# A change to a kernel

A Trainium2 kernel in raw Bass. Each change is traced through the code before it is run; then its result is given, and at the end why.

## The inputs

From the reference program:

~~~python
D_MODEL = 1024
BATCH = 1
SEQ = 1024
DEPTH = 1
M_WIDTH = D_MODEL // 2
M_HEADS = 4
M_HEAD_DIM = M_WIDTH // M_HEADS
M_CHUNK = 64
M_CONV = 4
N_WIDTH = D_MODEL - M_WIDTH
N_HEADS = 8
N_KV_GROUPS = 2
N_HEAD_DIM = N_WIDTH // N_HEADS
KV_WIDTH = N_KV_GROUPS * N_HEAD_DIM
CMP_BLOCK = 32
CMP_STRIDE = 16
CMP_HIDDEN = 2 * N_HEAD_DIM
SLC_BLOCK = 64
SLC_TOPK = 16
WINDOW = 512
NSA_Q_BLOCK = 32
ROPE_THETA = 10000.0
MOE_GROUPS = 4
EXPERTS_PER_GROUP = 8
N_EXPERTS = MOE_GROUPS * EXPERTS_PER_GROUP
TOP_K_IN_GROUP = 2
EXPERT_FF = D_MODEL // 2
MOE_ROW_BLOCK = 128
RMS_EPS = 1e-6
IN_WIDTHS = (M_WIDTH, M_WIDTH, M_WIDTH, M_WIDTH, M_HEADS, M_HEADS, N_WIDTH, KV_WIDTH, KV_WIDTH, KV_WIDTH, KV_WIDTH, KV_WIDTH, KV_WIDTH, 3 * N_HEADS)
IN_WIDTH = sum(IN_WIDTHS)
kernel_name = 'hybrid_mlstm_nsa_hmoe_block'
~~~

The reference program's inputs, by name, type and shape:

~~~text
x: float32 [1, 1024, 1024]
c: float32 [1, 1024]
positions: int32 [1, 1024]
ada_w: float32 [1, 1024, 6144]
ada_b: float32 [1, 6144]
norm_mix_pre: float32 [1, 1024]
norm_mix_post: float32 [1, 1024]
norm_ffn_pre: float32 [1, 1024]
norm_ffn_post: float32 [1, 1024]
w_in: float32 [1, 1024, 3360]
mlstm_conv_w: float32 [1, 4, 1024]
mlstm_gate_b: float32 [1, 8]
mlstm_head_norm: float32 [1, 512]
cmp_pe_k: float32 [1, 32, 64]
cmp_w1_k: float32 [1, 2048, 128]
cmp_w2_k: float32 [1, 128, 64]
cmp_pe_v: float32 [1, 32, 64]
cmp_w1_v: float32 [1, 2048, 128]
cmp_w2_v: float32 [1, 128, 64]
w_out: float32 [1, 1024, 1024]
router_grp_w: float32 [1, 1024, 4]
router_grp_b: float32 [1, 4]
router_exp_w: float32 [1, 1024, 32]
router_exp_b: float32 [1, 32]
expert_w1: float32 [1, 32, 1024, 512]
expert_w3: float32 [1, 32, 1024, 512]
expert_w2: float32 [1, 32, 512, 1024]
~~~

## The kernel

This version passes the check below. Parts that the changes do not touch are left out, as marked.

~~~python
from contextlib import ExitStack
import numpy as np
import concourse.bass as bass
from concourse import mybir
F32 = mybir.dt.float32
I32 = mybir.dt.int32
BF16 = mybir.dt.bfloat16
ALU = mybir.AluOpType
ACT = mybir.ActivationFunctionType
AX = mybir.AxisListType
P = 128
S = D = 1024
NT = S // P
KT = D // P
# ... lines 15 to 22 left out
NE = 32
NOV = 24
NB = 57
# ... lines 26 to 30 left out
MKT = 12294
V1 = MKT + 4096
RING2 = V1 + 4128
RING0 = RING2 + 4096
QT = RING0 + 8192
KSL, KWN, KCT = QT + 4096, QT + 5120, QT + 6144
VV = QT + 8224
# ... lines 38 to 54 left out
PINNED = (0, 16, 31)
ORDER = [0, 27, 1, 28, 2, 29, 14, 7, 30, 15, 8, 16, 3, 32, 17, 9, 18, 19, 4, 10, 20, 21, 5, 11, 22, 23, 12, 6, 24, 25, 13, 26, 31]
NQ = len(ORDER)
TWICE = ORDER.index(3)
assert ORDER[TWICE + 1] == NE
CAP_STEPS = (7, 14, 27)
ROUNDS, PER = 3, 8
# ... lines 62 to 65 left out
STEP_ROWS = [rows_of(place) for place in ORDER]
def loaded_for(q):
    return TWICE if q == TWICE + 1 else q
def weight_uses():
    first, last = [], []
# ... lines 71 to 88 left out
OVER_SLOT = [[SLOT_OF[USES[len(LOADS) - NS + 3 * s + j]] for j in range(3)] for s in range(2)]
OVER_FILLS = [[16 * fills[j] for j in slots] for slots in OVER_SLOT]
STORES = [0, 0]
# ... lines 92 to 97 stand in the diff
def job_list():
    jobs = ["vec"] + [("hT", 0, k) for k in range(KT)] + [("adam", 0)] + [("hT", 1, k) for k in range(4)]
    jobs += [("adam", 1)] + [("hT", 1, k) for k in range(4, KT)] + [("adam", 2), ("adam", 3), "ada03"]
    jobs += [("tok", t) for t in range(NT)] + [("kwn", c) for c in range(CH)] + ["gT"]
# ... lines 102 to 115 left out
    n_before = len(jobs)
    jobs += [("yT", t, n) for t in range(2) for n in range(2)] + ["shift"]
    for i in range(PAIRS + 1):
        for t in (2 * i - 2, 2 * i - 1) if i else ():
# ... lines 120 to 129 stand in the diff
def ring_items(d):
    w_in = d["w_in"].rearrange("(k p) n -> p k n", p=P)
# ... lines 132 to 151 left out
def build(nc, d, out):
    JOB, PLACE = job_list()
    ITEMS = ring_items(d)
    with ExitStack() as ctx:
        def sem(name):
            return ctx.enter_context(nc.semaphore(name))
        arena = ctx.enter_context(nc.sbuf_tensor("arena", [P, WORDS], F32))
        ps = ctx.enter_context(nc.psum_tensor("ps", [P, 8, 512], F32))
        def view(at, *shape, parts=P):
            n = int(np.prod(shape))
            v = arena[0:parts, at:at + n]
            if len(shape) == 2:
                v = v.rearrange("p (a b) -> p a b", b=shape[1])
            if len(shape) == 3:
                v = v.rearrange("p (a b c) -> p a b c", b=shape[1], c=shape[2])
            return v
# ... lines 168 to 263 left out
        exp_f, ln_f = sem("exp_f"), sem("ln_f")
        exp_in, exp_out = sem("exp_in"), sem("exp_out")
# ... lines 266 to 272 stand in the diff
        h_den, h_sq, h_sqrt, state_zero = sem("h_den"), sem("h_sq"), sem("h_sqrt"), sem("state_zero")
        small[0], late_end = masks_at, masks_end
        probs = {"s": [[view(S * (4 * g + h), S) for h in range(4)] for g in range(2)],
                 "w": [[view(MKT + 640 * (4 * g + h), 640) for h in range(4)] for g in range(2)]}
# ... lines 277 to 292 left out
        t2 = [view(at_, 512) for at_ in (E0 + 8192, MKT + 10702, MKT + 11214, MKT + 11726)]
        t4 = [view(10240 + 512 * k, 512) for k in range(4)]
        logits = view(MKT + 9728, NT, 36)
        def row_of(t):
# ... lines 297 to 311 stand in the diff
        gates2 = tiny(2, NT)
        row_tok = tiny(NB, dt=I32)
        row_f = tiny(NB)
        row_f64, row_f32 = tiny(CAP_STEPS[2] - CAP_STEPS[0]), tiny(NE - CAP_STEPS[2] + CAP_STEPS[1] - CAP_STEPS[0])
        row_64, row_32 = tiny(CAP_STEPS[2] - CAP_STEPS[0], dt=I32), tiny(NE - CAP_STEPS[2] + CAP_STEPS[1] - CAP_STEPS[0], dt=I32)
# ... lines 317 to 350 stand in the diff
        xgT = [view(RING0 + D * (2 + i), KT, P) for i in range(2)]
        yo = [view(RING0 + D * (4 + i), D) for i in range(2)]
        act1 = [view(RING0 + D * 6 + 512 * i, FF) for i in range(2)]
        hid_e = [view(RING0 + D * 7 + 512 * i, FF) for i in range(2)]
# ... lines 355 to 368 left out
        scale_f, shift_f = view(QT + 8192, KT), view(QT + 8200, KT)
# ... lines 370 to 377 left out
        rows_in, router_scaled, x2_half = sem("rows_in"), sem("router_scaled"), sem("x2_half")
        y_sqrt, x2_done = sem("y_sqrt"), sem("x2_done")
# ... lines 380 to 385 stand in the diff
        x2_stored, x2_in = [sem(f"x2_stored{i}") for i in range(2)], [sem(f"x2_in{t}") for t in range(NT)]
        idx_ready = [sem(f"idx_ready{i}") for i in range(2)]
        xg_in = [sem(f"xg_in{i}") for i in range(2)]
        xg_turned, xgT_ready = sem("xg_turned"), sem("xgT_ready")
        up_half, up_done, silu_done, hid_done = sem("up_half"), sem("up_done"), sem("silu_done"), sem("hid_done")
# ... lines 391 to 393 left out
        table_ready = sem("table_ready")
        mod_hop = sem("mod_hop")
        stage_f = sem("stage_f")
        idx_seen, store_seen = sem("idx_seen"), sem("store_seen")
        row_f_ready, parts_in, parts_ready = sem("row_f_ready"), sem("parts_in"), sem("parts_ready")
# ... lines 399 to 409 left out
        def event(*e):
            if e[0] == "scores":
                _, t, kind, h = e
# ... lines 413 to 449 left out
        for i, (t, kind, b) in enumerate(steps):
# ... lines 451 to 453 left out
            first = [n for n in now if after and n[0:2] == after[0:2]]
# ... lines 455 to 473 left out
        def turned_at(k, rows):
            per = 4 if rows > 64 else 8
            return ps[:, k // per, rows * (k % per):rows * (k % per) + rows]
        def bank(name):
            return ps[:, PLACE[name][0], :]
        def claim(eng, name):
            b, n = PLACE[name]
            if n:
                eng.wait_ge(bank_read[b], n)
            return bank(name)
        def ready(eng, name):
            eng.wait_ge(psum_ready, JOB[name] + 1)
            return bank(name)
        def read(ins, name):
            ins.then_inc(bank_read[PLACE[name][0]], 1)
        def was_read(eng, name):
            eng.wait_ge(bank_read[PLACE[name][0]], PLACE[name][1] + 1)
# ... lines 491 to 496 left out
        def end_stage(eng, k):
            eng.drain().then_inc(stage_end[k], 1)
            eng.wait_ge(stage_end[k], 4)
        def chain(eng, step):
            count = [0]
            def link(ins):
                count[0] += 1
                ins.then_inc(step, 1)
                eng.wait_ge(step, count[0])
# ... lines 506 to 511 left out
        def _(sp):
# ... lines 513 to 546 left out
            sp.dma_start(pos_i, d["positions"].broadcast_to([P, S])).then_inc(const_in, 16)
# ... lines 548 to 553 left out
            sp.dma_start(a_old, d_old.rearrange("r a -> a r").broadcast_to([P, 32])).then_inc(decay_in, 16)
            sp.wait_ge(stage_end["C"], 4)
            for i in range(IT_WOUT, IT_WOUT + 2):
                load_ring(i)
            with nc.allow_non_contiguous_dma(reason="two vectors of 1024, once"):
                sp.dma_start(d_mod[0].rearrange("(k p) -> p k", p=P), scale2).then_inc(mod_hop, 16)
                sp.dma_start(d_mod[1].rearrange("(k p) -> p k", p=P), mod[:, 24:32]).then_inc(mod_hop, 16)
                for i in range(2):
                    sp.dma_start(d_mod[2 + i].rearrange("(k p) -> p k", p=P), gm_col[:, i, :]).then_inc(mod_hop, 16)
# ... lines 563 to 565 left out
            sp.dma_start(b_router[:, 0:4], d["router_grp_b"].broadcast_to([P, 4])).then_inc(const_in, 16)
            sp.dma_start(b_router[:, 4:36], d["router_exp_b"].broadcast_to([P, NE])).then_inc(const_in, 16)
            sp.wait_ge(mod_hop, 64)
            sp.dma_start(scale_f, d_mod[0].rearrange("(p k) -> p k", p=P)).then_inc(mod_hop, 16)
            sp.dma_start(shift_f, d_mod[1].rearrange("(p k) -> p k", p=P)).then_inc(mod_hop, 16)
            sp.wait_ge(stage_end["D"], 4)
# ... lines 572 to 580 left out
            def slot_free(use):
# ... lines 582 to 585 left out
                elif n == 3:
                    sp.wait_ge(up_done, q + 1)
                else:
                    sp.wait_ge(down_done, q + 1)
            for i, row in enumerate((gm_row, gf_row)):
                sp.dma_start(row, d_mod[2 + i:3 + i, :].broadcast_to([P, D])).then_inc(rows_in, 16)
# ... lines 592 to 595 left out
            for t in range(NT):
                sp.wait_ge(x2_done, t + 1)
                sp.dma_start(d_x2[t * P:(t + 1) * P, :], xt[t % 2]).then_inc(x2_stored[t % 2], 16)
                sp.wait_ge(xn2_done, t + 1)
                sp.dma_start(d_xn.rearrange("(k s) n -> s k n", k=2)[t * P:(t + 1) * P],
                             xn2[t % 2].unsqueeze(1).broadcast_to([P, 2, D])).then_inc(xn_stored[t % 2], 16)
# ... lines 602 to 616 left out
            load_static(7)
            sp.wait_ge(psum_ready, JOB[("lg", NT - 1)] + 1)
# ... lines 619 to 626 stand in the diff
                e = sp.value_load(expert_at[place:place + 1, 0:1], min_val=0, max_val=NE - 1)
                if v >= NS:
                    slot_free(USES[v - NS])
                load_weight(SLOT_OF[LOADS[v]], n, e)
            def load_over(i, s):
                e = sp.value_load(block_tab[0:1, bass.ds(PER * i + s + 1, 1)], min_val=0, max_val=NE - 1)
                sp.wait_ge(down_done, PER * i + NQ - 3 + s)
                sp.sem_inc(idx_seen, 1)
                sp.wait_ge(up_done, PER * i + NQ - 1 + s)
                sp.sem_inc(idx_seen, 1)
                load_weight(OVER_SLOT[s % 2][0], 1, e)
                load_weight(OVER_SLOT[s % 2][1], 3, e)
# ... lines 639 to 644 stand in the diff
                    rest.enter_context(sp.If(PER * i + NE + s < sp_blocks))
                    load_over(i, s)
            sp.wait_ge(up_done, NQ)
# ... lines 648 to 652 left out
            sp.wait_ge(y_stored[NQ % 2], 16 * ((sp_blocks + 1) // 2) + STORES[NQ] - 8 * NE)
            sp.sem_inc(store_seen, 1)
            sp.wait_ge(y_stored[(NQ + 1) % 2], 16 * (sp_blocks // 2) + STORES[NQ + 1] - 8 * NE)
# ... lines 656 to 666 left out
        def _(pool):
# ... lines 668 to 675 left out
            nc.gpsimd.affine_select(out=cmask, in_=cmask, compare_op=ALU.is_ge, fill=NEG, base=-31,
                                    pattern=[[P, NT], [-16, HD]], channel_multiplier=1).then_inc(pool_const, 1)
# ... lines 678 to 695 left out
            for c in range(NT):
                nc.gpsimd.affine_select(out=bc[:, :, c, :], in_=bc[:, :, c, :], compare_op=ALU.is_ge, fill=NEG, base=0,
                                        pattern=[[0, MH], [1, P]], channel_multiplier=-1).then_inc(decay_masked, 1)
# ... lines 699 to 703 left out
            for m in (mask_s[:, S - P:S], mask_w[:, 512:640]):
                nc.gpsimd.affine_select(out=m, in_=m, compare_op=ALU.is_ge, fill=NEG, base=0,
                                        pattern=[[-1, P]], channel_multiplier=1).then_inc(masks_in, 1)
            nc.gpsimd.affine_select(out=mask_w[:, 0:P], in_=mask_w[:, 0:P], compare_op=ALU.is_gt, fill=NEG, base=0,
                                    pattern=[[1, P]], channel_multiplier=-1).then_inc(masks_in, 1)
            end_stage(pool, "C")
            link(nc.gpsimd.memset(ones_sq, 1.0))
# ... lines 711 to 724 stand in the diff
                    w = ring[n][:, k, :]
                    nc.gpsimd.tensor_scalar(w, w, cols[:, 88 + k:89 + k], None, ALU.mult).then_inc(wout_scaled, 1)
            pool.wait_ge(wout_scaled, 8)
            for k in range(4):
                nc.gpsimd.tensor_tensor(t1[k], ring[1][:, k, :], ring[0][:, k, :], ALU.subtract).then_inc(t_ready, 1)
            for k in range(4):
                pool.wait_ge(t_ready, k + 1)
                nc.gpsimd.tensor_tensor(t2[k], ring[1][:, 4 + k, :], t1[k], ALU.subtract).then_inc(t_ready, 1)
            for k in range(4):
                w = ring[1][:, k, :]
                nc.gpsimd.tensor_tensor(w, ring[1][:, 4 + k, :], w, ALU.subtract).then_inc(t_ready, 1)
            end_stage(pool, "D")
            link(nc.gpsimd.memset(ones_b, 1.0))
            pool.wait_ge(s_ready, 4)
# ... lines 739 to 747 stand in the diff
                    pool.wait_ge(xg_turned, q - 1)
                pool.indirect_dma_start(xg[q % 2][0:rows, :], None, d_xn,
                                        bass.IndirectOffsetOnAxis(ap=row_tok[0:rows, place:place + 1], axis=0),
                                        bounds_check=2 * S - 1, oob_is_err=False).then_inc(xg_in[q % 2], 16)
            def scatter_rows(q):
                rows, place, y = STEP_ROWS[q], ORDER[q], yo[q % 2]
                pool.wait_ge(yo_ready, q + 1)
                for width in parts_of(rows):
                    if width == P:
                        to, at_, y = d_y, row_tok[:, place:place + 1], yo[q % 2]
                    elif width == 64:
                        to, y = d_y.rearrange("r (a n) -> (r a) n", a=2), yo[q % 2][:, 0:512]
                        at_ = row_64[:, place - CAP_STEPS[0]:place - CAP_STEPS[0] + 1]
                    else:
                        to, y = d_y.rearrange("r (a n) -> (r a) n", a=4), yo[q % 2][:, 512:768]
                        j = place - CAP_STEPS[0] if rows == 96 else place - CAP_STEPS[2] + CAP_STEPS[1] - CAP_STEPS[0]
# ... lines 764 to 770 stand in the diff
                    gather_rows(q + 3)
                if q == 2:
                    pool.wait_ge(parts_ready, 3)
                scatter_rows(q - 1)
            def gather_over(i, s):
                pool.wait_ge(xg_turned, PER * i + NQ - 1 + s)
                pool.wait_ge(y_stored[(NQ + s) % 2], 8 * PER * i + 16 * (s // 2) + STORES[NQ + s % 2])
                nc.gpsimd.tensor_copy(idx_col[s % 2], row_tok[:, bass.ds(PER * i + NE + 1 + s, 1)]).then_inc(idx_ready[s % 2], 1)
                pool.wait_ge(idx_ready[s % 2], PER // 2 * i + s // 2 + 1)
                pool.sem_inc(idx_seen, 1)
                pool.indirect_dma_start(xg[(NQ + s) % 2], None, d_xn,
                                        bass.IndirectOffsetOnAxis(ap=idx_col[s % 2], axis=0),
                                        bounds_check=2 * S - 1, oob_is_err=False).then_inc(xg_in[(NQ + s) % 2], 16)
            def scatter_over(i, s):
                pool.wait_ge(yo_ready, PER * i + NQ + 1 + s)
                pool.sem_inc(idx_seen, 1)
                pool.indirect_dma_start(d_y, bass.IndirectOffsetOnAxis(ap=idx_col[s % 2], axis=0), yo[(NQ + s) % 2], None,
                                        bounds_check=2 * S - 1, oob_is_err=False).then_inc(y_stored[(NQ + s) % 2], 16)
            pool.wait_ge(table_ready, 1)
# ... lines 790 to 796 left out
        def _(act):
            link = chain(act, act_step)
            was_read(act, "vec")
            nc.scalar.activation(sc_rep, cols[:, 80:88].unsqueeze(2).broadcast_to([P, KT, 32]), ACT.Silu).then_inc(silu_c, 1)
# ... lines 801 to 949 left out
            for e in EVENTS:
                if e[0] == "scores":
                    _, t, kind, h = e
# ... lines 953 to 968 left out
                if e[0] == "out_copy":
                    _, t, kind = e
# ... lines 971 to 974 left out
            act.drain().then_inc(stage_end["D"], 1)
# ... lines 976 to 986 left out
            def keep_first(i):
                act.wait_ge(p_done, product_at(i, 1))
                if i:
                    act.wait_ge(x2_done, 2 * i - 1)
# ... lines 991 to 998 left out
            def square_x(t):
                act.wait_ge(x2_done, t + 1)
# ... lines 1001 to 1031 left out
            square_x(NT - 1)
            e_router(NT - 1)
# ... lines 1034 to 1040 stand in the diff
                    if width == P:
                        last = nc.scalar.activation(act1[s], ps[:, 2, :], ACT.Silu)
                    elif width == 64:
                        last = nc.scalar.activation(act1[s][64:128, :], ps[0:64, 2, :], ACT.Silu)
# ... lines 1045 to 1050 stand in the diff
                for n in range(2):
                    act.dma_start(row_f64[64 * n:64 * n + 64, :], row_f[0:64, CAP_STEPS[0]:CAP_STEPS[2]]).then_inc(parts_in, 16)
                for n in range(4):
# ... lines 1054 to 1060 stand in the diff
            with act.Fori(0, ROUNDS) as i, ExitStack() as rest:
                for s in range(PER):
                    rest.enter_context(act.If(PER * i + NE + s < a_blocks))
                    gated(PER * i + NQ + s, (NQ + s) % 2, P)
            for j, t in enumerate(BY_PRODUCT):
                for k in range(2):
                    nc.scalar.activation(diag_g[:, j, k, :], ident, ACT.Copy, scale=gates2[:, k, t:t + 1]).then_inc(gate_diag, 1)
            act.drain().then_inc(stage_f, 1)
            def scale_first(t):
                act.wait_ge(tile_in[t], 48)
                nc.scalar.activation(y1[t], y1[t], ACT.Copy, scale=gates2[:, 0, t:t + 1]).then_inc(g_scaled, 1)
# ... lines 1072 to 1089 left out
        def _(pe):
            def last_of(ins):
                ins.then_inc(psum_ready, 1)
# ... lines 1093 to 1261 left out
            for e in EVENTS:
                if e[0] == "scores":
                    _, t, kind, h = e
# ... lines 1265 to 1275 left out
                    else:
                        src = kslT if kind == "s" else kwnT
                        first, n = P * key_blocks(t, kind)[0], key_count(t, kind)
# ... lines 1279 to 1286 left out
                if e[0] == "turn":
                    _, t, kind, i = e
# ... lines 1289 to 1305 left out
                if e[0] == "values":
                    _, t, kind, i = e
# ... lines 1308 to 1362 left out
            def e_product(i, m):
# ... lines 1364 to 1367 left out
                if m == 1:
# ... lines 1369 to 1371 left out
                    if i >= 2:
                        pe.wait_ge(x2_done, 2 * (i - 2) + 1)
# ... lines 1374 to 1405 left out
            for i in range(PAIRS + 1):
                if i < PAIRS:
                    e_product(i, 1)
                if i == 0:
                    pe.wait_ge(stage_end["D"], 4)
# ... lines 1411 to 1435 left out
            pe.wait_ge(hots_ready, 1)
            b = claim(pe, "rank")
# ... lines 1438 to 1452 stand in the diff
                    pe.wait_ge(xgT_ready, q)
# ... lines 1454 to 1460 stand in the diff
                        pe.wait_ge(w_in[slots[n]], loaded[n])
                        for k in range(KT):
# ... lines 1463 to 1468 stand in the diff
                for width in parts_of(rows):
                    lo, span = rows - 32 if width == 32 else 0, 512 * width // 64
                    for k in range(KT):
                        for j in range(P // width):
                            n, at_ = span * j // 512, span * j % 512
                            last = nc.tensor.matmul(ps[width * j:width * j + width, 2 if width == 64 else 3, 0:span],
                                                    xgT[s][:, k, lo:lo + width], w_up[slots[n]][:, k, at_:at_ + span],
                                                    start=(k == 0), stop=(k == KT - 1))
                            if k == KT - 1 and at_ + span == 512 and width == parts_of(rows)[-1]:
                                last.then_inc((up_half, up_done)[n], 1)
# ... lines 1479 to 1491 left out
            def f_down(q, s, rows, slot, loaded, first=False):
                pe.wait_ge(hidT_ready, q + 1)
                pe.wait_ge(w_in[slot], loaded)
# ... lines 1495 to 1511 left out
            def place_of(n, q):
# ... lines 1513 to 1519 stand in the diff
            f_turn(0, 0, STEP_ROWS[0], 1, True)
            for q in range(NQ):
# ... lines 1522 to 1528 left out
            def over_block(i, s):
                q, slots, b = PER * i + NQ + s, OVER_SLOT[s % 2], (NQ + s) % 2
                nth = PER // 2 * i + s // 2
                loaded = [16 * nth + 16 + n for n in OVER_FILLS[s % 2]]
# ... lines 1533 to 1536 left out
            pe.wait_ge(table_ready, 1)
# ... lines 1538 to 1552 left out
        def _(dve):
# ... lines 1554 to 1568 left out
            def sum_modulation(i):
# ... lines 1570 to 1575 left out
                for k in range(1, KT):
                    ins = V.scalar_tensor_tensor(to, w[:, k, :], sc_col[:, k:k + 1], to, ALU.mult, ALU.add)
# ... lines 1578 to 1585 left out
            V.tensor_reduce(one_of_32, ident[:, 0::32], AX.X, ALU.add).then_inc(one_ready, 1)
# ... lines 1587 to 1686 left out
            for i, n in enumerate(("mq", "mk")):
                dst = (mqT, mkT)[i]
                for j in range(4):
# ... lines 1690 to 1694 left out
                    for s in range(1, 4):
                        ins = V.scalar_tensor_tensor(dst[:, j, :], conv_raw[:, m % 2, s:s + S], tap(s), dst[:, j, :],
# ... lines 1697 to 1737 left out
            def combine(c):
                n_, inv = num[c % 2], inv_den[:, c % 2, :]
# ... lines 1740 to 1769 left out
            for n_event, e in enumerate(EVENTS):
# ... lines 1771 to 1773 left out
                if e[0] == "scores":
                    _, t, kind, h = e
# ... lines 1776 to 1805 left out
                if e[0] == "out_turn":
# ... lines 1807 to 1815 left out
                    for k in (1, 0):
                        V.tensor_tensor(scaled[k], ps[:, 4 + k, :].rearrange("p (a n) -> p a n", n=HD),
                                        rsum[:, 1 + k, :].unsqueeze(2).broadcast_to([P, 8, HD]), ALU.mult).then_inc(outs_read[k], 1)
# ... lines 1819 to 1843 left out
            def left_sums(i):
# ... lines 1845 to 1852 left out
                V.tensor_tensor(s2, s1, a[:, 0:4], ALU.subtract).then_inc(s_ready, 1)
            def late_left_sums(i):
# ... lines 1855 to 1859 left out
                V.tensor_tensor(s4, a[:, 4:8], s2, ALU.subtract).then_inc(s_ready, 1)
                V.tensor_tensor(c[:, 0:4], a[:, 0:4], c[:, 0:4], ALU.subtract).then_inc(s_ready, 1)
# ... lines 1862 to 1864 left out
            def add_x(t):
# ... lines 1866 to 1873 left out
                for n in range(2):
                    half = slice(512 * n, 512 * n + 512)
                    V.tensor_tensor(xt[t % 2][:, half], xt[t % 2][:, half], y[:, half], ALU.add).then_inc((x2_half, x2_done)[n], 1)
# ... lines 1877 to 1884 left out
            dve.wait_ge(const_in, 208)
            V.tensor_tensor(w_shift, w_router, mod[:, 24:32].unsqueeze(2).broadcast_to([P, KT, 36]), ALU.mult).then_inc(router_scaled, 1)
# ... lines 1887 to 1896 stand in the diff
                low, high = row_of(b)[:, 0:512], row_of(b)[:, 512:1024]
                if i:
# ... lines 1899 to 1956 left out
            V.tensor_tensor(e2, m2, m1, ALU.subtract).then_inc(exp_args, 1)
            for k, oh in enumerate((oh1, oh2)):
                link(V.tensor_tensor(hot[k], ohg.unsqueeze(3).broadcast_to([P, NT, 4, 8]),
# ... lines 1960 to 1977 stand in the diff
            link(V.scalar_tensor_tensor(key, total_, float(NE), key_bias, ALU.mult, ALU.add))
# ... lines 1979 to 1984 stand in the diff
            link(V.scalar_tensor_tensor(shrink, place, float(CAP_STEPS[1]), shrink, ALU.is_ge, ALU.add))
            link(V.scalar_tensor_tensor(shrink, place, float(CAP_STEPS[2]), shrink, ALU.is_ge, ALU.add))
            link(V.tensor_scalar(cap, shrink, -32.0, float(P), ALU.mult, ALU.add))
# ... lines 1988 to 1994 left out
            link(V.tensor_reduce(n_top, over_top, AX.X, ALU.add))
            link(V.tensor_tensor_scan(over_inc, ones32, over, 0.0, ALU.mult, ALU.add))
# ... lines 1997 to 2005 stand in the diff
            link(V.tensor_tensor(slot, slot, far, ALU.add))
            link(V.tensor_tensor(picked, hot2, slot.rearrange("p t e -> p (t e)").unsqueeze(1).broadcast_to([P, 2, NT * NE]), ALU.mult))
            link(V.tensor_reduce(dest_f.rearrange("p k t -> p (k t)"), picked.rearrange("p k (t e) -> p (k t) e", e=NE), AX.X, ALU.add))
# ... lines 2009 to 2016 left out
            V.tensor_tensor(tok_hot[:, :, 0, :], tok_hot[:, :, 1, :], tile_no.unsqueeze(2).broadcast_to([P, 2 * NT, NB]),
                            ALU.mult).then_inc(toks_hot, 1)
            dve.wait_ge(toks_hot, 1)
            V.tensor_scalar(tok_hot[:, :, 1, :], tok_hot[:, :, 1, :], pos_id, None, ALU.mult).then_inc(toks_hot, 1)
# ... lines 2021 to 2034 stand in the diff
            link(V.tensor_scalar(own[0:1, 0:NOV], first(iota_o), n_top[0:1, :], None, ALU.subtract))
            link(V.tensor_tensor(first(top), first(top), first(iota32), ALU.mult))
            link(V.tensor_reduce(top_id[0:1, :], first(top), AX.X, ALU.add))
            link(V.tensor_tensor(ov_cmp[0:1], one(over_inc, 1), own[0:1, 0:NOV].unsqueeze(2).broadcast_to([1, NOV, NE]), ALU.is_le))
            link(V.tensor_reduce(tabf[0:1, 0:NOV], ov_cmp[0:1], AX.X, ALU.add))
            link(V.tensor_scalar(tabf[0:1, 0:NOV], tabf[0:1, 0:NOV], float(NE - 1), None, ALU.min))
            link(V.tensor_scalar(own[0:1, 0:NOV], own[0:1, 0:NOV], 0.0, None, ALU.is_lt))
# ... lines 2042 to 2054 stand in the diff
                for width in parts_of(rows):
                    if width == P:
# ... lines 2057 to 2067 left out
            def result(q, s, rows, stored):
                dve.wait_ge(down_done, q + 1)
                if stored is not None:
                    dve.wait_ge(y_stored[s], stored)
                lo, hi = {P: (0, D), 96: (0, 768), 64: (0, 512), 32: (512, 768)}[rows]
# ... lines 2073 to 2085 stand in the diff
                    f_turned(q + 1, (q + 1) % 2, STEP_ROWS[q + 1], q + 1 < 2)
# ... lines 2087 to 2092 stand in the diff
                f_turned(q, b, P)
                hidden(q, b, P)
# ... lines 2095 to 2102 left out
            def add_experts(t):
                dve.wait_ge(g_scaled, t // 2 + 1)
                a = y1[t]
                V.scalar_tensor_tensor(a, y2[t], gates2[:, 1, t:t + 1], a, ALU.mult, ALU.add).then_inc(g_added, 1)
# ... lines 2107 to 2139 left out
~~~

## The check

Each version is built for the chip and then run in the instruction-level simulator with its race detector on. The run must end, and the outputs must be finite and agree with the reference within bounds. A version can fail by a data race, a semaphore race, a deadlock, NaN or inf, wrong values, a read of memory that it has not written, or a refusal by the build. The simulator fills memory that was never written with NaN and refuses most reads of bytes that still belong to an earlier tile.

## Change 1, to the kernel above

~~~diff
--- before.py
+++ after.py
@@ -92,6 +92,7 @@
 for rows in STEP_ROWS:
     STORES.append(STORES[-2] + 16 * len(parts_of(rows)))
 TURN_BANKS = (1, 2, 3)
+ROUTE_BANK = {"rank": 6, "table0": 5, "table": 7}
 P_BANK = {6: 6, 7: 6, 5: 5, 4: 5, 3: 7}
 def product_bank(i, m):
     return P_BANK[m] if m in P_BANK else 4 * (i % 2)
@@ -120,10 +121,10 @@
             jobs += [("xT2", t, 0), ("xT2", t, 1), ("lg", t)]
         if i + 1 < PAIRS:
             jobs += [("yT", t, n) for t in (2 * i + 2, 2 * i + 3) for n in range(2)]
-    jobs += ["rank", "table"]
+    jobs += ["rank", "table0", "table"]
     place, used = {}, [0] * 8
     for i, n in enumerate(jobs):
-        b = i % 8 if i < n_before else TURN_BANKS[(i - n_before) % len(TURN_BANKS)]
+        b = i % 8 if i < n_before else ROUTE_BANK.get(n, TURN_BANKS[(i - n_before) % len(TURN_BANKS)])
         place[n] = (b, used[b])
         used[b] += 1
     return {n: i for i, n in enumerate(jobs)}, place
@@ -266,7 +267,7 @@
         hop_out, hop_in = sem("hop_out"), sem("hop_in")
         sg_done = sem("sg_done")
         act_step, dve_step, pool_step = sem("act_step"), sem("dve_step"), sem("pool_step")
-        stage_end = {c: sem(f"stage_end{c}") for c in "CDE"}
+        stage_end = {c: sem(f"stage_end{c}") for c in "CD"}
         v1_ones, mk_silu = sem("v1_ones"), sem("mk_silu")
         hbias_ready = sem("hbias_ready")
         decay_in, decay_masked, decay_exp = sem("decay_in"), sem("decay_masked"), sem("decay_exp")
@@ -297,15 +298,14 @@
             return y_row[(t // 2 + 1 - t % 2) % 2]
         w_router = view(MKT + 10016, KT, 36)
         b_router = view(MKT + 10304, 36)
-        iota_b, iota128 = view(MKT + 10604, NB), view(MKT + 10476, P)
-        iota32, iota8, iota4 = view(MKT + 10388, NE), view(MKT + 10420, 8), view(MKT + 10428, 4)
+        iota_b, iota128, iota32 = view(VV, NB), view(VV + 64, P), view(VV + 192, NE)
+        iota_o, tile_no, pos_id = view(VV + 224, NOV), view(VV + 248, 2 * NT), view(VV + 264, 1)
+        iota8, iota4 = view(MKT + 10420, 8), view(MKT + 10428, 4)
         iota8m, iota4m = view(MKT + 10432, 8), view(MKT + 10440, 4)
-        iota_o = view(MKT + 10340, NOV)
-        tile_no = view(MKT + 10460, 2 * NT)
-        key_bias, pos_id = view(MKT + 10664, NE), view(MKT + 10700, 1)
-        lane_hot = view(RING0, NT * P).bitcast(BF16).rearrange("p (n l) -> p n l", l=P)
-        tok_hot = view(RING0 + 2 * NT * P, 2 * NT * NB).bitcast(BF16).rearrange("p (n a b) -> p n a b", a=2, b=NB)
-        pair_cmp = view(RING0, NE, NE)
+        key_bias, lane_no = view(MKT + 10664, NE), view(MKT + 10700, 1)
+        lane_hot0 = view(RING0, NT * P // 2).bitcast(BF16).rearrange("p (n l) -> p n l", l=P)
+        lane_hot = view(RING0 + D, NT * P).bitcast(BF16).rearrange("p (n l) -> p n l", l=P)
+        pair_cmp, picked = view(RING0 + D, NE, NE), view(RING0 + D, 2, NT * NE)
         gm_row, gf_row = view(VV, D), view(VV + D, D)
         ys, y_base, rs_y, xs_, rs_x = tiny(2, 2), tiny(2), tiny(2), tiny(2), tiny(2)
         w_shift = view(6656, KT, 36)
@@ -317,34 +317,38 @@
         part_of_2, part_of_4 = tiny(1), tiny(1)
         block_tab = tiny(32, parts=1, dt=I32)
         expert_at = tiny(1, dt=I32)
-        ra = [RING0 + 3456]
+        ra = [[RING0 + 3 * D, RING0 + 6 * D], [RING0 + 6 * D + 512, RING0 + 8 * D]]
         def route(*shape, dt=F32):
-            v = view(ra[0], *shape)
-            ra[0] += int(np.prod(shape))
-            assert ra[0] <= RING0 + 8192
+            n = int(np.prod(shape))
+            area = ra[0] if ra[0][0] + n <= ra[0][1] else ra[1]
+            v = view(area[0], *shape)
+            area[0] += n
+            assert area[0] <= area[1]
             return v if dt is F32 else v.bitcast(dt)
+        tok_hot_words = route(2 * NT * NB)
+        tok_hot = tok_hot_words.bitcast(BF16).rearrange("p (n a b) -> p n a b", a=2, b=NB)
+        ov_cmp = tok_hot_words[:, 0:NOV * NE].rearrange("p (a b) -> p a b", b=NE)
+        hot2 = route(2, NT * NE)
+        rank, slot, far = (route(NT, NE) for _ in range(3))
+        counts, segment, run_sum = (route(NE, NT) for _ in range(3))
+        prod = route(NT, 4, 8)
         mg, sg_, ig, m1, i1, m2, i2, e2 = (route(NT) for _ in range(8))
         dg, eqg, ohg = route(NT, 4), route(NT, 4), route(NT, 4)
         lin, eqe, cand, oh1, oh2 = (route(NT, 8) for _ in range(5))
-        prod = route(NT, 4, 8)
-        hot2 = route(2, NT * NE)
         hot = [hot2[:, k, :].rearrange("p (t g e) -> p t g e", g=4, e=8) for k in range(2)]
-        rank, slot, far = (route(NT, NE) for _ in range(3))
         hots = route(NT * NE // 2).bitcast(BF16).rearrange("p (t e) -> p t e", e=NE)
         tile_part = route(NB)
-        counts = route(NE, NT)
-        picked = view(RING0 + 1024, 2, NT * NE)
-        segment, run_sum = view(RING0 + 2944, NE, NT), view(RING0 + 3200, NE, NT)
         key, place, shrink, cap, excess, over, over_inc, base, jump, ones32, own = (route(NE) for _ in range(11))
         top, not_top, over_top = (route(NE) for _ in range(3))
         n_top, top_id = route(1), route(1)
         over_i = route(NE, dt=I32)
         dest_f, dest = route(2, NT), route(2, NT, dt=I32)
         own_sum = route(1)
-        ov_cmp = route(NOV, NE)
         tabf = route(32)
         lane_i, blk_i = route(2, NT, dt=I32), route(2, NT, dt=I32)
         lane_f, blk_f = route(2, NT), route(2, NT)
+        not_hot, run_0, lane_0 = (route(NT) for _ in range(3))
+        tok_pair = route(NT).bitcast(BF16).rearrange("p (t a) -> p t a", a=2)
         w_up = [view(at_, KT, FF) for at_ in SLOT]
         w_down = [view(at_, 4, D) for at_ in SLOT]
         xg = [view(RING0 + D * i, D) for i in range(2)]
@@ -380,6 +384,8 @@
         x_sqrt, xn2_done = sem("x_sqrt"), sem("xn2_done")
         p_done, p1_out, u_done, c_done = sem("p_done"), sem("p1_out"), sem("u_done"), sem("c_done")
         s_ready, t_ready, t4_ready = sem("s_ready"), sem("t_ready"), sem("t4_ready")
+        early_hot, expert_known = sem("early_hot"), sem("expert_known")
+        late_const = sem("late_const")
         xn_stored = [sem(f"xn_stored{i}") for i in range(2)]
         exp_args, exps_done, hots_ready, slots_hot, toks_hot = sem("exp_args"), sem("exps_done"), sem("hots_ready"), sem("slots_hot"), sem("toks_hot")
         w_in = [sem(f"w_in{j}") for j in range(NS)]
@@ -619,8 +625,7 @@
             for s in range(2):
                 sp.wait_ge(xn_stored[s], 16 * PAIRS)
             load_static(5)
-            sp.wait_ge(stage_end["E"], 4)
-            sp.wait_ge(table_ready, 1)
+            sp.wait_ge(expert_known, 1)
             for v in range(NS - 1, len(LOADS)):
                 n, q = LOADS[v]
                 place = ORDER[q]
@@ -639,6 +644,7 @@
                 sp.wait_ge(down_done, PER * i + NQ - 1 + s)
                 sp.sem_inc(idx_seen, 1)
                 load_weight(OVER_SLOT[s % 2][2], 2, e)
+            sp.wait_ge(table_ready, 1)
             sp_blocks = sp.value_load(block_tab[0:1, 28:29], min_val=NE, max_val=NB)
             with sp.Fori(0, ROUNDS) as i, ExitStack() as rest:
                 for s in range(PER):
@@ -711,14 +717,12 @@
             link(nc.gpsimd.memset(lower, 0.0))
             link(nc.gpsimd.affine_select(out=lower, in_=lower, compare_op=ALU.is_gt, fill=-1.0, base=0,
                                          pattern=[[1, P]], channel_multiplier=-1))
-            for v_, n_, b_ in ((iota32, NE, 0), (iota8, 8, 0), (iota4, 4, 0), (iota8m, 8, -64), (iota4m, 4, -64),
-                               (iota_o, NOV, 0), (iota_b, NB, 0), (iota128, P, 0)):
+            for v_, n_, b_ in ((iota8, 8, 0), (iota4, 4, 0), (iota8m, 8, -64), (iota4m, 4, -64)):
                 nc.gpsimd.iota(v_, [[1, n_]], base=b_, channel_multiplier=0, allow_small_or_imprecise_dtypes=True)
-            nc.gpsimd.iota(pos_id, [[0, 1]], base=0, channel_multiplier=1, allow_small_or_imprecise_dtypes=True)
+            nc.gpsimd.iota(lane_no, [[0, 1]], base=0, channel_multiplier=1, allow_small_or_imprecise_dtypes=True)
             link(nc.gpsimd.iota(key_bias, [[-1, NE]], base=NE - 1, channel_multiplier=0, allow_small_or_imprecise_dtypes=True))
             for at_, e in enumerate(PINNED):
                 nc.gpsimd.memset(key_bias[:, e:e + 1], float(1000000 * (3 - at_) + NE - 1 - e))
-            nc.gpsimd.iota(tile_no, [[NT, 2], [1, NT]], base=-4 * NT, channel_multiplier=0, allow_small_or_imprecise_dtypes=True)
             for n in range(2):
                 pool.wait_ge(ring_in[n], ring_want[IT_WOUT + n])
                 for k in range(4):
@@ -739,9 +743,16 @@
             for k in range(4):
                 pool.wait_ge(t_ready, 4 + k + 1)
                 nc.gpsimd.tensor_tensor(t4[k], ring[0][:, 4 + k, :], t2[k], ALU.subtract).then_inc(t4_ready, 1)
+            pool.wait_ge(x2_done, NT)
+            nc.gpsimd.iota(tile_no, [[NT, 2], [1, NT]], base=-4 * NT, channel_multiplier=0,
+                           allow_small_or_imprecise_dtypes=True).then_inc(late_const, 1)
+            nc.gpsimd.iota(pos_id, [[0, 1]], base=0, channel_multiplier=1,
+                           allow_small_or_imprecise_dtypes=True).then_inc(late_const, 1)
+            for v_, n_ in ((iota128, P), (iota32, NE), (iota_b, NB), (iota_o, NOV)):
+                nc.gpsimd.iota(v_, [[1, n_]], base=0, channel_multiplier=0,
+                               allow_small_or_imprecise_dtypes=True).then_inc(late_const, 1)
             for s in range(2):
                 pool.wait_ge(xn_stored[s], 16 * NT // 2)
-            end_stage(pool, "E")
             def gather_rows(q):
                 rows, place = STEP_ROWS[q], ORDER[q]
                 if q >= 2:
@@ -764,7 +775,10 @@
                         at_ = row_32[:, j:j + 1]
                     pool.indirect_dma_start(to, bass.IndirectOffsetOnAxis(ap=at_, axis=0), y, None,
                                             bounds_check=2 * S * P // width - 1, oob_is_err=False).then_inc(y_stored[q % 2], 16)
-            for q in range(4):
+            was_read(pool, "table0")
+            gather_rows(0)
+            was_read(pool, "table")
+            for q in range(1, 4):
                 gather_rows(q)
             for q in range(1, NQ + 1):
                 if q + 3 < NQ:
@@ -1034,7 +1048,6 @@
             act.wait_ge(exp_args, 1)
             nc.scalar.activation(dg, dg, ACT.Exp).then_inc(exps_done, 1)
             nc.scalar.activation(e2, e2, ACT.Exp).then_inc(exps_done, 1)
-            end_stage(act, "E")
             def gated(q, s, rows):
                 act.wait_ge(up_half, q + 1)
                 for width in parts_of(rows):
@@ -1045,6 +1058,7 @@
                     else:
                         last = nc.scalar.activation(hid_e[s][64:128, 0:256], ps[0:64, 3, 0:256], ACT.Silu)
                 last.then_inc(silu_done, 1)
+            gated(0, 0, STEP_ROWS[0])
             act.wait_ge(row_f_ready, 1)
             wide, tail, last = (CAP_STEPS[2] - CAP_STEPS[0], CAP_STEPS[1] - CAP_STEPS[0], NE - CAP_STEPS[2])
             with nc.allow_non_contiguous_dma(reason="a few columns of row numbers, once"):
@@ -1054,7 +1068,7 @@
                     lanes = slice(32 * n, 32 * n + 32)
                     act.dma_start(row_f32[lanes, 0:tail], row_f[64:96, CAP_STEPS[0]:CAP_STEPS[1]]).then_inc(parts_in, 16)
                     act.dma_start(row_f32[lanes, tail:tail + last], row_f[0:32, CAP_STEPS[2]:NE]).then_inc(parts_in, 16)
-            for q in range(NQ):
+            for q in range(1, NQ):
                 gated(q, q % 2, STEP_ROWS[q])
             act.wait_ge(table_ready, 1)
             a_blocks = act.value_load(block_tab[0:1, 28:29], min_val=NE, max_val=NB)
@@ -1438,15 +1452,21 @@
             hv = hots.rearrange("p t e -> p (t e)")
             nc.tensor.matmul(b[:, 0:256], lower, hv, start=True, stop=True)
             last_of(nc.tensor.matmul(b[:, 256:512], ones_b, hv, start=True, stop=True))
-            b = claim(pe, "table")
-            pe.wait_ge(toks_hot, 2)
-            for n in range(2 * NT):
-                if n % 4 == 0:
-                    pe.wait_ge(slots_hot, n // 4 + 1)
-                last = nc.tensor.matmul(b[:, 0:2 * NB], lane_hot[:, n, :], tok_hot[:, n].rearrange("p a b -> p (a b)"),
-                                        start=(n == 0), stop=(n == 2 * NT - 1))
+            b = claim(pe, "table0")
+            for t in range(NT):
+                if t % 4 == 0:
+                    pe.wait_ge(early_hot, t // 4 + 1)
+                last = nc.tensor.matmul(b[:, 0:2], lane_hot0[:, t, :], tok_pair[:, t, :], start=(t == 0), stop=(t == NT - 1))
             last_of(last)
-            end_stage(pe, "E")
+            def whole_table():
+                b = claim(pe, "table")
+                pe.wait_ge(toks_hot, 2)
+                for n in range(2 * NT):
+                    if n % 4 == 0:
+                        pe.wait_ge(slots_hot, n // 4 + 1)
+                    last = nc.tensor.matmul(b[:, 0:2 * NB], lane_hot[:, n, :], tok_hot[:, n].rearrange("p a b -> p (a b)"),
+                                            start=(n == 0), stop=(n == 2 * NT - 1))
+                last_of(last)
             def f_turn(q, s, rows, landed, first=False):
                 pe.wait_ge(xg_in[s], 16 * landed)
                 if not first:
@@ -1454,7 +1474,7 @@
                 for k in range(KT):
                     last = nc.tensor.transpose(turned_at(k, rows), xg[s][0:rows, k::KT], ident[0:rows, 0:rows])
                 last.then_inc(xg_turned, 1)
-            def f_up(q, s, rows, slots, loaded):
+            def f_up(q, s, rows, slots, loaded, between=None):
                 pe.wait_ge(xgT_ready, q + 1)
                 if rows == P:
                     for n in range(2):
@@ -1463,6 +1483,8 @@
                             last = nc.tensor.matmul(ps[:, 2 + n, :], xgT[s][:, k, :], w_up[slots[n]][:, k, :],
                                                     start=(k == 0), stop=(k == KT - 1))
                         last.then_inc((up_half, up_done)[n], 1)
+                        if n == 0 and between:
+                            between()
                     return
                 for n in range(2):
                     pe.wait_ge(w_in[slots[n]], loaded[n])
@@ -1513,7 +1535,7 @@
                 return SLOT_OF[(n, loaded_for(q))], FILLS[(n, loaded_for(q))]
             def static_up(q):
                 places = [place_of(n, q) for n in (1, 3)]
-                f_up(q, q % 2, STEP_ROWS[q], [j for j, _ in places], [w for _, w in places])
+                f_up(q, q % 2, STEP_ROWS[q], [j for j, _ in places], [w for _, w in places], None if q else whole_table)
             def static_down(q):
                 slot, loaded = place_of(2, q)
                 f_down(q, q % 2, STEP_ROWS[q], slot, loaded, q == 0)
@@ -1887,10 +1909,10 @@
             dve.wait_ge(router_scaled, 1)
             V.tensor_tensor(w_router, w_router, scale2.unsqueeze(2).broadcast_to([P, KT, 36]), ALU.mult).then_inc(router_scaled, 1)
             late_left_sums(0)
-            V.tensor_scalar(part_of_2, pos_id, 64.0, None, ALU.is_ge)
-            link(V.tensor_scalar(part_of_4, pos_id, 32.0, None, ALU.is_ge))
+            V.tensor_scalar(part_of_2, lane_no, 64.0, None, ALU.is_ge)
+            link(V.tensor_scalar(part_of_4, lane_no, 32.0, None, ALU.is_ge))
             for edge in (64.0, 96.0):
-                link(V.scalar_tensor_tensor(part_of_4, pos_id, edge, part_of_4, ALU.is_ge, ALU.add))
+                link(V.scalar_tensor_tensor(part_of_4, lane_no, edge, part_of_4, ALU.is_ge, ALU.add))
             dve.wait_ge(rows_in, 32)
             for i in range(PAIRS):
                 a, b = 2 * i, 2 * i + 1
@@ -1960,18 +1982,37 @@
                                      oh.unsqueeze(2).broadcast_to([P, NT, 4, 8]), ALU.mult))
             h0, h1_ = (v.rearrange("p t g e -> p t (g e)") for v in hot)
             V.tensor_tensor(hots, h0, h1_, ALU.add).then_inc(hots_ready, 1)
-            dve.wait_ge(exps_done, 2)
-            link(V.tensor_reduce(sg_, dg, AX.X, ALU.add))
-            link(V.scalar_tensor_tensor(sg_, e2, 1.0, sg_, ALU.add, ALU.mult))
-            link(V.reciprocal(gates2[:, 0, :], sg_))
-            link(V.tensor_tensor(gates2[:, 1, :], gates2[:, 0, :], e2, ALU.mult))
+            def f_turned(q, s, rows, first=False):
+                dve.wait_ge(xg_turned, q + 1)
+                if not first:
+                    dve.wait_ge(up_done, q - 1)
+                for k in range(KT):
+                    last = V.tensor_scalar(xgT[s][:, k, 0:rows], turned_at(k, rows), scale_f[:, k:k + 1], shift_f[:, k:k + 1], ALU.mult, ALU.add)
+                last.then_inc(xgT_ready, 1)
+            e0 = PINNED[ORDER[0]]
+            dve.wait_ge(hots_ready, 1)
+            dve.wait_ge(late_const, 3)
+            link(V.tensor_scalar(not_hot, hots[:, :, e0], -512.0, 512.0, ALU.mult, ALU.add))
+            link(V.scalar_tensor_tensor(tok_pair[:, :, 0], h1_[:, :, e0], float(NT), tile_no[:, 0:NT], ALU.mult, ALU.add))
+            link(V.tensor_copy(tok_pair[:, :, 1], pos_id.broadcast_to([P, NT])))
             V.memset(ones32, 1.0)
             link(V.memset(segment, 1.0))
             link(V.memset(segment[:, :, 0], 0.0))
             b = ready(dve, "rank")
+            link(V.tensor_tensor_scan(run_0, ones32[:, 0:NT], b[:, 256:512].rearrange("p (t e) -> p t e", e=NE)[:, :, e0], 0.0,
+                                      ALU.mult, ALU.add))
+            link(V.tensor_tensor(lane_0, b[:, 0:256].rearrange("p (t e) -> p t e", e=NE)[:, :, e0], run_0, ALU.add))
+            link(V.tensor_tensor(lane_0, lane_0, not_hot, ALU.add))
+            for n in range(0, NT, 4):
+                V.tensor_tensor(lane_hot0[:, n:n + 4, :], iota128.unsqueeze(1).broadcast_to([P, 4, P]),
+                                lane_0[:, n:n + 4].unsqueeze(2).broadcast_to([P, 4, P]), ALU.is_equal).then_inc(early_hot, 1)
             link(V.tensor_copy(counts, b[:, 256:512].rearrange("p (t e) -> p e t", e=NE)))
             link(V.tensor_tensor_scan(run_sum.rearrange("p e t -> p (e t)"), segment.rearrange("p e t -> p (e t)"),
                                       counts.rearrange("p e t -> p (e t)"), 0.0, ALU.mult, ALU.add))
+            b = ready(dve, "table0")
+            link(V.tensor_scalar(tile_part[:, 0:1], b[:, 0:1], float(P), float(4 * S), ALU.mult, ALU.add))
+            read(V.tensor_tensor(row_tok[:, 0:1], b[:, 1:2], tile_part[:, 0:1], ALU.add), "table0")
+            b = bank("rank")
             total_ = run_sum[:, :, NT - 1]
             read(V.tensor_tensor(rank, b[:, 0:256].rearrange("p (t e) -> p t e", e=NE), run_sum.rearrange("p e t -> p t e"),
                                  ALU.add), "rank")
@@ -1979,6 +2020,10 @@
             link(V.tensor_tensor(pair_cmp, key.unsqueeze(2).broadcast_to([P, NE, NE]), key.unsqueeze(1).broadcast_to([P, NE, NE]),
                                  ALU.is_lt))
             link(V.tensor_reduce(place, pair_cmp, AX.X, ALU.add))
+            dve.wait_ge(late_const, 6)
+            link(V.scalar_tensor_tensor(own, place, pos_id, iota32, ALU.is_equal, ALU.mult))
+            link(V.tensor_reduce(own_sum, own, AX.X, ALU.add))
+            V.tensor_copy(expert_at, own_sum).then_inc(expert_known, 1)
             V.tensor_scalar(top, place, 3.0, None, ALU.is_equal)
             V.tensor_scalar(not_top, place, 3.0, None, ALU.not_equal)
             link(V.tensor_scalar(shrink, place, float(CAP_STEPS[0]), None, ALU.is_ge))
@@ -1997,9 +2042,11 @@
             link(V.tensor_tensor(jump, over_inc, over, ALU.subtract))
             link(V.scalar_tensor_tensor(jump, jump, n_top, not_top, ALU.add, ALU.mult))
             link(V.scalar_tensor_tensor(jump, jump, float(NE), place, ALU.add, ALU.subtract))
-            V.scalar_tensor_tensor(jump, jump, float(P), cap, ALU.mult, ALU.subtract)
+            link(V.scalar_tensor_tensor(jump, jump, float(P), cap, ALU.mult, ALU.subtract))
             link(V.tensor_scalar(base, place, float(P), None, ALU.mult))
             row = lambda v: v.unsqueeze(1).broadcast_to([P, NT, NE])
+            dve.wait_ge(mod_hop, 96)
+            f_turned(0, 0, STEP_ROWS[0], True)
             link(V.tensor_tensor(far, rank, row(cap), ALU.is_ge))
             link(V.tensor_tensor(far, far, row(jump), ALU.mult))
             link(V.tensor_tensor(slot, rank, row(base), ALU.add))
@@ -2021,14 +2068,16 @@
             for n in range(0, 2 * NT, 4):
                 V.tensor_tensor(lane_hot[:, n:n + 4, :], iota128.unsqueeze(1).broadcast_to([P, 4, P]),
                                 lane_n[:, n:n + 4].unsqueeze(2).broadcast_to([P, 4, P]), ALU.is_equal).then_inc(slots_hot, 1)
-            link(V.scalar_tensor_tensor(own, place, pos_id, iota32, ALU.is_equal, ALU.mult))
-            link(V.tensor_reduce(own_sum, own, AX.X, ALU.add))
-            V.tensor_copy(expert_at, own_sum)
+            dve.wait_ge(exps_done, 2)
+            link(V.tensor_reduce(sg_, dg, AX.X, ALU.add))
+            link(V.scalar_tensor_tensor(sg_, e2, 1.0, sg_, ALU.add, ALU.mult))
+            link(V.reciprocal(gates2[:, 0, :], sg_))
+            link(V.tensor_tensor(gates2[:, 1, :], gates2[:, 0, :], e2, ALU.mult))
             b = ready(dve, "table")
-            link(V.tensor_scalar(tile_part, b[:, 0:NB], float(P), float(4 * S), ALU.mult, ALU.add))
-            read(V.tensor_tensor(row_tok, b[:, NB:2 * NB], tile_part, ALU.add), "table")
-            end_stage(dve, "E")
-            V.tensor_copy(row_f, row_tok).then_inc(row_f_ready, 1)
+            link(V.tensor_scalar(tile_part[:, 1:NB], b[:, 1:NB], float(P), float(4 * S), ALU.mult, ALU.add))
+            read(V.tensor_tensor(row_tok[:, 1:NB], b[:, NB + 1:2 * NB], tile_part[:, 1:NB], ALU.add), "table")
+            was_read(dve, "table")
+            V.tensor_copy(row_f[:, 1:NB], row_tok[:, 1:NB]).then_inc(row_f_ready, 1)
             one = lambda v, *s: v[0:1, :].unsqueeze(s[0]).broadcast_to([1, NOV, NE])
             link(V.memset(tabf[0:1, :], 0.0))
             first = lambda v: v[0:1, :]
@@ -2042,13 +2091,6 @@
             link(V.scalar_tensor_tensor(tabf[0:1, 0:NOV], own[0:1, 0:NOV], top_id[0:1, :], tabf[0:1, 0:NOV], ALU.mult, ALU.add))
             link(V.tensor_scalar(tabf[0:1, 28:29], over_inc[0:1, NE - 1:NE], n_top[0:1, :], float(NE - 1), ALU.add, ALU.add))
             V.tensor_copy(block_tab, tabf[0:1, :]).then_inc(table_ready, 1)
-            def f_turned(q, s, rows, first=False):
-                dve.wait_ge(xg_turned, q + 1)
-                if not first:
-                    dve.wait_ge(up_done, q - 1)
-                for k in range(KT):
-                    last = V.tensor_scalar(xgT[s][:, k, 0:rows], turned_at(k, rows), scale_f[:, k:k + 1], shift_f[:, k:k + 1], ALU.mult, ALU.add)
-                last.then_inc(xgT_ready, 1)
             def hidden(q, s, rows):
                 dve.wait_ge(silu_done, q + 1)
                 dve.wait_ge(up_done, q + 1)
@@ -2073,13 +2115,6 @@
                 V.tensor_copy(yo[s][:, lo:hi], ps[:, 6:8, :].rearrange("p a b -> p (a b)")[:, lo:hi]).then_inc(yo_ready, 1)
             def static_result(q):
                 result(q, q % 2, STEP_ROWS[q], STORES[q] if q >= 2 else None)
-            dve.wait_ge(mod_hop, 96)
-            f_turned(0, 0, STEP_ROWS[0], True)
-            dve.wait_ge(parts_in, 160)
-            n_tail = CAP_STEPS[1] - CAP_STEPS[0]
-            V.tensor_scalar(row_64, row_f64, 2.0, part_of_2, ALU.mult, ALU.add).then_inc(parts_ready, 1)
-            for cols_ in (slice(0, n_tail), slice(n_tail, n_tail + NE - CAP_STEPS[2])):
-                V.tensor_scalar(row_32[:, cols_], row_f32[:, cols_], 4.0, part_of_4, ALU.mult, ALU.add).then_inc(parts_ready, 1)
             for q in range(NQ):
                 hidden(q, q % 2, STEP_ROWS[q])
                 if q + 1 < NQ:
@@ -2087,6 +2122,12 @@
                 if q:
                     static_result(q - 1)
                 hidden_turned(q, q % 2, STEP_ROWS[q], q < 2)
+                if q == 0:
+                    dve.wait_ge(parts_in, 160)
+                    n_tail = CAP_STEPS[1] - CAP_STEPS[0]
+                    V.tensor_scalar(row_64, row_f64, 2.0, part_of_2, ALU.mult, ALU.add).then_inc(parts_ready, 1)
+                    for cols_ in (slice(0, n_tail), slice(n_tail, n_tail + NE - CAP_STEPS[2])):
+                        V.tensor_scalar(row_32[:, cols_], row_f32[:, cols_], 4.0, part_of_4, ALU.mult, ALU.add).then_inc(parts_ready, 1)
             static_result(NQ - 1)
             def over_block(i, s):
                 q, b = PER * i + NQ + s, (NQ + s) % 2
~~~

### Trace

1. The diff, hunk by hunk.
   - `ROUTE_BANK`: rank goes to bank 6, the new job `table0` to bank 5, and table to bank 7.
   - `stage_endE` goes. `early_hot`, `expert_known` and `late_const` come.
   - Views: `iota_b`, `iota128`, `iota32`, `iota_o`, `tile_no` and `pos_id` move to VV, `lane_no` is in MKT, `lane_hot` and `pair_cmp` move in RING0, and `lane_hot0` is new there. `route` gets two areas.
   - SP: waits `expert_known`, and later `table_ready`.
   - Pool: late iotas, gather 0 after `table0`, gathers 1 to 3 after `table`.
   - ACT: `gated(0)` precedes the `row_f_ready` wait.
   - PE: a small `table0` matmul group, and `whole_table` inside `f_up(0)`.
   - DVE: early lane computation, early `expert_at`, `f_turned(0)` before the slots, gates later, parts after `hidden_turned(0)`.

2. Space in `route`. Offsets are from RING0. Area 1 is 3072..6144 and area 2 is 6656..8192.
   - `tok_hot_words` is 2*8*57 = 912, to 3984. `hot2` ends at 4496, three of 256 at 5264, and three more at 6032.
   - `prod` (256) does not fit, so it takes 6656..6912. Eight of 8 end at 6096 and `dg` at 6128.
   - `eqg` and `ohg` take area 2 to 6976, five of 64 to 7296, `hots` to 7424, `tile_part` to 7481, eleven of 32 to 7833, and three more to 7929.
   - `over_i` ends at 7961, `dest_f` and `dest` at 7993, `tabf` at 8025, the four lane/block arrays at 8089, `run_0` and `lane_0` at 8105, and `tok_pair` at 8113.
   - The single words and `not_hot` end at 6139 in area 1. Both asserts hold. `ov_cmp` needs 768 of the 912 words.

3. Do early pipeline writes hit live routing data?
   - Gather 0 writes `xg[0]` at 0..1024, where `lane_hot0` has 0..512. Pool first runs `was_read(pool, "table0")`, which follows PE's last `table0` matmul.
   - `f_turned(0)` writes 2048..3072, below area 1. `gated(0)` with 128 rows writes `act1[0]` at 6144..6656, exactly the gap between areas.
   - `hid_e[0]` at 7168 lies in area 2, but `hidden(0)` runs on DVE after `block_tab`.
   - `gated(1)` waits `up_half` 2, which needs `xgT_ready` 2 from DVE, later still. `xg[1]` covers `lane_hot`, and gather 1 waits `was_read(pool, "table")`. Closed.

4. Do rows skipped by gather 0 hold NaN? `xg[0]` words 512..1024 are no longer covered by lane data. They lie in `ring[0]`, which held finite fp32 W_out data read by Pool as `ring[0][:, k, :]`. Words 0..512 hold pairs of bf16 0 or 1, finite as fp32. Unused lanes stay separate through the products. Closed.

5. Values of `table0`. `tile_no[:, 0:8]` is -32+t. Column 0 is -32+t+8*h1, so times 128 plus 4096 gives 128t+1024*h1, and the lane number is added. That is row k*S+s.
   - An empty lane gives 4096, above the bound 2047, and is skipped. All bf16 inputs are small exact integers.
   - `not_hot` is 0 or 512. The scan makes inclusive tile totals, as `run_sum` does, and `lower` supplies the same correction as in `rank`.
   - `e0 = PINNED[0] = 0`. Its bias of 3000000 puts it at place 0, where the cap is 128. A rank above 127 matches no `iota128` entry. The early column equals the full table's.

6. New operand legality. The scan and the `lane_0` add each have one PSUM input, as VectorE permits. `tok_pair` is bf16 in SBUF, and the matmul output is [128,2] fp32 in one bank. All iotas go to SBUF. Nothing illegal is visible.

7. Constants. Pool waits `x2_done` 8 before writing VV..VV+265, the front of `gm_row`. The name suggests the multiplier behind x2, finished by then, though its reading lines are left out. `gf_row` starts at VV+1024 and is untouched.
   - Increments come in Pool's order: `tile_no`, `pos_id`, `iota128`, then `iota32`, `iota_b`, `iota_o`. `late_const` 3 covers the early lanes and 6 covers `own`. The parts use `lane_no`, written under the stage D barrier.

8. PSUM without the stage E barrier.
   - Products had used banks 5, 6 and 7. Rank depends on the last logits, hence on all `x2_done`, which consume those products.
   - `f_turn(0)` writes banks 0 and 1 after `xg_in`, hence after DVE's `table0` read, which follows the router's evacuations through `hots`. Banks 2 and 3 come later.
   - Rank is read again from bank 6 while PE has only bank 5, then 0 to 3, then 7. `f_down(0)` into 6 and 7 waits `hidT_ready` 1, later than both DVE table reads. These waits avoid the collision that the Trainium skill's PSUM page warns of.

9. SP's early loads. After `expert_known` it fills the last first-use slot. If that slot is RING2 (MKT+8224..12320), it covers logits, router weights, `key_bias`, `iota8` and `lane_no`.
   - Logits, `key_bias` and `lane_no` are read before `V.tensor_copy(expert_at, own_sum).then_inc(expert_known, 1)`. The constants read later (`iota32`, `iota128`, `iota_b`, `iota_o`, `tile_no`, `pos_id`) are now at VV. The slot addresses are left out, but the relocation covers this case.
   - `own` is overwritten later on DVE only after `own_sum` was taken. SP's block count still waits `table_ready`.

10. Is there a wait cycle?
    - DVE writes `lane_hot0`; PE runs `table0`; DVE writes `row_tok[:, 0:1]`; Pool gathers 0; PE turns 0; DVE runs `f_turned(0)`, giving `xgT_ready` 1.
    - PE runs the first half of `f_up(0)`, giving `up_half` 1, then waits `toks_hot` 2 and `slots_hot` 1 to 4. DVE issues these without waiting for `up_done`.
    - PE finishes table; DVE writes `row_tok[:, 1:NB]`; Pool gathers 1. ACT's `gated(0)` needs only `up_half` 1, then `row_f_ready` follows. The ten part DMAs give 160.
    - Pool waits `parts_ready` 3 at q = 2, before `scatter_rows(1)`, the first to use `row_32`. Its gather 4 needs `xg_turned` 3, for which DVE's `f_turned(1)` already ran at q = 0.
    - One question stays: a PE loop issuing `f_turn(1)` before `static_up(0)` would block on gather 1, which needs `whole_table`. Those loop lines are left out. Printed DVE order (`hidden(q)`, then `f_turned(q+1)`) fits up first, then turn.

11. Counts and same-engine order. `psum_ready` increments rank, table0, table in `jobs` order, and no other `last_of` between them is printed. `bank_read` targets follow each bank's `used` count.
    - `ones32` has two linked memsets between it and the scan, and VectorE's queue is strict FIFO. `jump` is now linked. `exps_done` is waited before the gates, and `gates2` is finished before `table_ready`, which ACT waits before reading it. A middle step such as q = 16 is unchanged, and the last static step has no `gather_rows` after it.

12. Weighing. No printed line gives a fault. The riskiest new access is gather 0 over `lane_hot0` while routing continues. `was_read(pool, "table0")`, together with route areas that avoid `xg[0]`, `xgT[0]` and `act1[0]`, closes it. The residual risks are the unseen PE loop order, the slot map and the net two more semaphores. The forecast is a pass.

Verdict before the run: it passes the check (chance of passing: 77 in 100).

### Result

The version passed the check. It also gave the right result on a Trainium2 chip.

## Why change 1 passed

A near version failed with a data race:

~~~text
RaceCondition: Single-core race (core 0)
READ(arena) without proper synchronization with prior op WRITE(arena) which is Pool instruction #76, but this READ is only synchronized with Pool instructions through #75.
Prior Instruction I-2020 :  PL Iota out=[dt.float32@arena_set+41030:[[53200, 128], [1, 57]]] pattern=[[1, 57]] base=0 channel_multiplier=0  update:S[late_const]++1
Current Instruction I-11633 : DVE TensorTensor wait:S[dve_step]>=310 out=[dt.bfloat16@arena_set+55429:[[106400, 128], [114, 16], [1, 57]]] in=[dt.float32@arena_set+41030:[[53200, 128], [0, 16], [1, 57]], dt.float32@arena_set+32687:[[53200, 128], [1, 16], [0, 57]]] op=AluOpType.is_equal  update:S[dve_step]++1
~~~

From that version to this one:

~~~diff
--- before.py
+++ after.py
@@ -2021,5 +2021,5 @@
                                  ALU.is_lt))
             link(V.tensor_reduce(place, pair_cmp, AX.X, ALU.add))
-            dve.wait_ge(late_const, 4)
+            dve.wait_ge(late_const, 6)
             link(V.scalar_tensor_tensor(own, place, pos_id, iota32, ALU.is_equal, ALU.mult))
             link(V.tensor_reduce(own_sum, own, AX.X, ALU.add))
~~~

The easiest place to break is the move of the routing constants. They used to be written before `end_stage(pool, "D")`. Now six iotas run on Pool after `pool.wait_ge(x2_done, NT)`, and the stage E barrier is gone, so only `late_const` orders them before VectorE's reads.

In Pool's order they are `tile_no`, `pos_id`, `iota128`, `iota32`, `iota_b`, `iota_o`. Each adds 1, so `iota_b` is covered only from 5 and `iota_o` only from 6. The early lanes use the first three and wait for 3. The next line to read a constant, `own`, needs `iota32`, for which 4 would do. But `dve.wait_ge(late_const, 6)` is also the last wait on this semaphore before `tok_hot` reads `iota_b` and before `first(iota_o)`.

The near version waited for 4. Its message names that pair: the Iota with `pattern=[[1, 57]]`, Pool #76, read by a TensorTensor that writes `[114, 16], [1, 57]`, ordered only through #75, which is the `iota32` iota. The only differing line is 4 against 6. `iota_o` would likewise have had no `late_const` wait of its own (not run).

The rule comes from the code and the message; the skill's overview also says engines run unsynchronised except through semaphores. The simulator pass alone does not settle the chip; the reported chip run does so for its result.

The trace in hindsight. The forecast was right. Step 7 decided it: it gives Pool's order and the two counts correctly. It stops at "6 covers `own`", though, and `own` needs only 4. The readers that need 5 and 6, `tok_hot` with `iota_b` and `own[0:1, 0:NOV]` with `iota_o`, are not traced, and step 12 ranks gather 0 as the riskiest access instead. The real risk is therefore only partly closed.

Two details of the trace are false, and neither changes the forecast. Step 8 says that PE goes through banks 0 to 3 and then 7, but `between()` runs after the `n == 0` half of `f_up(0)`, so table is written to bank 7 after bank 2 and before bank 3, as step 10 has it. Step 5 gives the bias of expert 0 as 3000000, but `float(1000000 * (3 - at_) + NE - 1 - e)` gives 3000031. The `route` sums, the 160 of ten part DMAs and the net two semaphores recount correctly.

Step 4 (old ring contents), step 9 (slot addresses) and step 10 (PE loop order) rested on left-out lines. The pass settles that the loop order does not deadlock and that this run had no NaN, slot race or semaphore shortage.

To carry over. When constants move behind a counted semaphore and a barrier is removed, list every later reader of each constant and check that the last wait before it reaches that constant's own place in the producer's order, not just the count that the next line needs.
